# A change to a kernel

A Trainium2 kernel in Tile. Each change is traced through the code before it is run; then its result is given, and at the end why.

## The inputs

From the reference program:

~~~python
D_MODEL = 1024
BATCH = 1
SEQ = 512
DEPTH = 1
N_META = 16
BLOCK = 128
PAD_FRONT = BLOCK - N_META
N_HEADS = 8
QK_NOPE = 64
QK_ROPE = 32
V_DIM = 64
Q_LORA = 256
KV_LORA = 128
ROPE_THETA = 10000.0
ATTN_SCALE = (QK_NOPE + QK_ROPE) ** -0.5
ATTN_WIDTH = N_HEADS * V_DIM
CONV_DIM = 512
CONV_GROUPS = 8
CONV_W = 3
MIX_WIDTH = ATTN_WIDTH + CONV_DIM
IN_COLS = Q_LORA + KV_LORA + QK_ROPE + 3 * CONV_DIM
SPLITS = [Q_LORA, Q_LORA + KV_LORA, Q_LORA + KV_LORA + QK_ROPE,
          Q_LORA + KV_LORA + QK_ROPE + CONV_DIM, Q_LORA + KV_LORA + QK_ROPE + 2 * CONV_DIM]
N_GROUPS = 4
EXPERTS_PER_GROUP = 8
N_EXPERTS = N_GROUPS * EXPERTS_PER_GROUP
TOP_K = 2
D_FF = 256
EPS = 1e-6
NEG_INF = -1e30
kernel_name = "hymba_mla_shortconv_hier_moe"
_drawn_inputs = setup_inputs
def setup_inputs(seed: int = 0) -> dict:
    key = jax.random.key(seed)
    ks = jax.random.split(key, 32)
    f32 = jnp.float32
    def nrm(k, shape, fan_in):
        return jax.random.normal(k, shape, f32) * (fan_in ** -0.5)
    def gain(k, shape):
        return 1.0 + 0.05 * jax.random.normal(k, shape, f32)
    L = DEPTH
    return {
        "x": jax.random.normal(ks[0], (BATCH, SEQ, D_MODEL), f32),
        "positions": jnp.broadcast_to(jnp.arange(SEQ, dtype=jnp.int32), (BATCH, SEQ)),
        "meta_tokens": jax.random.normal(ks[1], (N_META, D_MODEL), f32),
        "pre_mix_norm": gain(ks[2], (L, D_MODEL)),
        "w_in": nrm(ks[3], (L, D_MODEL, IN_COLS), D_MODEL),
        "q_norm": gain(ks[4], (L, Q_LORA)),
        "w_uq": nrm(ks[5], (L, Q_LORA, N_HEADS * (QK_NOPE + QK_ROPE)), Q_LORA),
        "kv_norm": gain(ks[6], (L, KV_LORA)),
        "w_ukv": nrm(ks[7], (L, KV_LORA, N_HEADS * (QK_NOPE + V_DIM)), KV_LORA),
        "conv_w": nrm(ks[8], (L, CONV_W, CONV_DIM), CONV_W),
        "attn_out_norm": gain(ks[9], (L, ATTN_WIDTH)),
        "conv_out_norm": gain(ks[10], (L, CONV_DIM)),
        "w_out": nrm(ks[11], (L, MIX_WIDTH, D_MODEL), MIX_WIDTH),
        "post_mix_norm": gain(ks[12], (L, D_MODEL)),
        "pre_ffn_norm": gain(ks[13], (L, D_MODEL)),
        "w_group_router": nrm(ks[14], (L, D_MODEL, N_GROUPS), D_MODEL),
        "b_group_router": 0.01 * jax.random.normal(ks[15], (L, N_GROUPS), f32),
        "w_expert_router": nrm(ks[16], (L, D_MODEL, N_EXPERTS), D_MODEL),
        "b_expert_router": 0.01 * jax.random.normal(ks[17], (L, N_EXPERTS), f32),
        "w_gate": nrm(ks[18], (L, N_EXPERTS, D_MODEL, D_FF), D_MODEL),
        "w_up": nrm(ks[19], (L, N_EXPERTS, D_MODEL, D_FF), D_MODEL),
        "w_down": nrm(ks[20], (L, N_EXPERTS, D_FF, D_MODEL), D_FF),
        "w_sh_gate": nrm(ks[21], (L, D_MODEL, D_FF), D_MODEL),
        "w_sh_up": nrm(ks[22], (L, D_MODEL, D_FF), D_MODEL),
        "w_sh_down": nrm(ks[23], (L, D_FF, D_MODEL), D_FF),
        "post_ffn_norm": gain(ks[24], (L, D_MODEL)),
    }
def setup_inputs(seed=0):
    import zlib
    import numpy as np
    out = dict(_drawn_inputs(seed))
    spreads = {}
    factors = {'b_group_router': 82.935, 'b_expert_router': 3.627}
    for name, (base, spread) in spreads.items():
        noise = np.random.default_rng([zlib.crc32(name.encode()), seed]).standard_normal(out[name].shape)
        drawn = base * np.exp(spread * noise) if base else spread * noise
        out[name] = __import__('jax').numpy.asarray(drawn.astype(out[name].dtype))
    for name, factor in factors.items():
        out[name] = (out[name] * factor).astype(out[name].dtype)
    return out
~~~

## The kernel

This version passes the check below. Parts that the changes do not touch are left out, as marked.

~~~python
from contextlib import ExitStack
import concourse.bass as bass
import concourse.tile as tile
from concourse import mybir
from concourse.bass import ds
from concourse._compat import with_exitstack
F32 = mybir.dt.float32
F32R = mybir.dt.float32r
BF = mybir.dt.bfloat16
I32 = mybir.dt.int32
AF = mybir.ActivationFunctionType
OP = mybir.AluOpType
AX = mybir.AxisListType
ENG = mybir.EngineType
IOA = bass.IndirectOffsetOnAxis
P = 128
D = 1024
NT = 4
H = 8
SEQ = 512
NMETA = 16
EPS = 1e-6
SCALE = float((64 + 32) ** -0.5)
NE = 32
NP = NE // 2
CAP = 64
BIG = 2048
NEG = -1.0e30
NSLOT = 25
SW = 2056
HLPAIRS = ((0, 0), (0, 1), (1, 0))
INF = float("inf")
NBANK = 8
WARM = 20
AHEAD = 3
OUT_M = 7
K_WO = 1
CONV_FIRST = 10
GLAT = 9.0
W_IDLE = 2.0
LOOK = 3
LAST_EARLY = ()
S_AT = 2
INJ = (3,)
M_BIAS = 5.0
F_ALT = ()
S_GO = 2
P_ROUTER = 0
P_ROUTE = 1
G_POOL = 6
LAT = 0.13
LAT_FROM_PE = 0.28
LAT_TO_PE = 0.2
GROUPS = ((0, 2), (2, 4))
POOL_M = 4
PE_PAIRS = 2
class Progress:
    def __init__(self):
        self.t = dict.fromkeys(("PE", "DVE", "ACT", "POOL", "SP", "DMA"), 0.0)
        self.seen = {}
# ... lines 61 to 74 left out
    def when(self, ap, write=False, eng="PE"):
        name, lo, hi, p0, p1 = self.span(ap)
        t = 0.0
        for a, b, q0, q1, end, w, e in self.seen.get(name, ()):
            if (w or write) and a < hi and lo < b and q0 < p1 and p0 < q1:
                if e != eng:
                    end += LAT_FROM_PE if e == "PE" else LAT_TO_PE if eng == "PE" else LAT
                elif e != "PE" and not write:
                    end += LAT
                t = max(t, end)
        return t
    def mark(self, ap, end, write, eng=None):
        name, lo, hi, p0, p1 = self.span(ap)
        old = self.seen.get(name, [])
        if write:
            old = [r for r in old if not (lo <= r[0] and r[1] <= hi and p0 <= r[2] and r[3] <= p1)]
        self.seen[name] = old[-60:] + [(lo, hi, p0, p1, end, write, eng)]
    def last(self, tile):
        return max([r[4] for r in self.seen.get(tile.name, ())], default=0.0)
    def cost(self, eng, op, outs, ins):
        n = max(q.free_size() for q in outs + ins)
        psum = any(q.space == bass.MemoryType.PSUM for q in outs + ins)
        if eng == "ACT":
            return 0.06 + n / 1200
        if eng == "POOL":
            return 0.13 + n * (0.0008 if op in ("memset", "iota") else 0.0023 if n > 16 else 0.18)
        if op == "reciprocal":
            return 0.06 + n * 0.006
        fast = op in ("tensor_copy", "tensor_scalar", "memset") and not psum
        return 0.065 + n / (1920 if fast else 960)
    def note(self, eng, op, a, k, cost=None):
        def ap(q):
            return hasattr(q, "tensor") and hasattr(q, "ap")
# ... lines 108 to 135 left out
    def __init__(self, real, name, progress):
        self.real, self.name, self.progress = real, name, progress
    def __getattr__(self, op):
        f = getattr(self.real, op)
        def call(*a, **k):
            r = f(*a, **k)
            self.progress.note(self.name, op, a, k)
            return r
        return call
@with_exitstack
def hymba_kernel(ctx: ExitStack, tc: tile.TileContext, xT, xmT, x, meta, cpk, pos, wqkv, wconv, wuq, wukv,
                 wout, we, g_mix, g_ffn, g_post, wr, br, out):
    nc = tc.nc
    cp = ctx.enter_context(tc.tile_pool(name="cp", bufs=1))
    wk = ctx.enter_context(tc.tile_pool(name="wk", bufs=2))
    sl = ctx.enter_context(tc.tile_pool(name="sl", bufs=NSLOT))
    pp = ctx.enter_context(tc.tile_pool(name="pp", bufs=NBANK, space=bass.MemoryType.PSUM))
    dr = ctx.enter_context(tc.tile_pool(name="dr", bufs=1, space=bass.MemoryType.DRAM))
    ctx.enter_context(tc.manual_schedule())
    PR = Progress()
    V, S, G, Y = (Engine(e, n, PR) for e, n in ((nc.vector, "DVE"), (nc.scalar, "ACT"), (nc.gpsimd, "POOL"),
                                                (nc.sync, "SP")))
    T = nc.tensor
# ... lines 159 to 164 left out
    def slot(name, dt=F32):
        assert Slots.avail, (name, list(Slots.have))
        t = sl.tile([P, SW], dt, name=name, tag="w")
        PR.mark(t, Slots.avail.pop(0), True)
        return t
    def pump():
        while Slots.want and len(Slots.avail) >= len(Slots.want[0][0]):
            names, dt, box = Slots.want.pop(0)
            box.extend(slot(n, dt) for n in names)
        while not Slots.want and Slots.queue and len(Slots.avail) > (Slots.keep if Slots.queue[0][3] is None else 1):
            if Slots.queue[0][3] and not Slots.queue[0][3]():
                break
            name, src, n, _ = Slots.queue.pop(0)
            t = slot(f"ld {name}")
            Y.dma_start(t[:, :n] if len(src.shape) == 2 else t[:, :n].rearrange("p (q d) -> p q d", q=2), src)
            Slots.have[name] = t
    def rel(*tiles):
        Slots.avail += [PR.last(t) for t in tiles]
        pump()
    def keep(n):
        Slots.keep = n
        pump()
    def take(names, *tiles):
        Slots.avail += [PR.last(t) for t in tiles]
        r = [slot(n) for n in names]
        pump()
        return r
    def reserve(*names, dt=F32):
        box = []
        Slots.want.append((names, dt, box))
        pump()
        return box
    def got(name):
        if name not in Slots.have:
            raise RuntimeError(f"{name} is not loaded: free {len(Slots.avail)}, keep {Slots.keep}")
        return Slots.have.pop(name)
    banks = []
    held = []
    def done(t):
        if t in held:
            return INF
        r = PR.seen.get(t.name, ())
        w = max([q[4] for q in r if q[5]], default=0.0)
        e = max([q[4] for q in r if not q[5]], default=-1.0)
        return e if e >= w else INF
    def bank(name):
        t = pp.tile([P, 512], F32, name=name, tag="ps")
        if len(banks) >= NBANK:
            old = min(banks, key=done)
            assert done(old) < INF, (name, [b.name for b in banks])
            PR.mark(t, done(old), True)
            banks.remove(old)
        banks.append(t)
        return t
    def small(shape, name, dt=F32, bufs=1):
        return wk.tile(shape, dt, name=name, bufs=bufs)
    work = []
    def spawn(gen, prio):
        work.append([prio, len(work), None, gen])
        work.sort(key=lambda w: w[0])
# ... lines 225 to 243 left out
    def at(*aps):
        return lambda: max(PR.when(a) for a in aps)
    def free_bank(n=1):
        def f():
            if len(banks) + n <= NBANK:
                return 0.0
            return sorted(done(b) for b in banks)[len(banks) + n - NBANK - 1]
        return f
    def room(n):
        return lambda: 0.0 if len(Slots.avail) >= n else INF
    def loaded(*names):
        return lambda: 0.0 if all(n in Slots.have for n in names) else INF
    def flag(d, *names):
        return lambda: 0.0 if all(n in d for n in names) else INF
    def idle(*eng, early=0.5):
        return lambda: max(PR.t[e] for e in eng) - early
    def every(*needs):
        return lambda: max(f() for f in needs)
    def pe(f, cost, o, *ins, **kw):
        f(o, *ins, **kw)
        PR.note("PE", "mm", (o,) + ins, {}, cost)
    def mm(o, l, r, **kw):
        n = r.free_size()
        cost = max(4 * n / 2400, 0.19) if r.dtype == F32 else max(n / 2400, 0.107 if r.dtype == F32R else 0.055)
        pe(T.matmul, cost, o, l, r, **kw)
    def mm3(o, l, r, start=True, stop=True):
        for n, (a, b) in enumerate(HLPAIRS):
            mm(o, l[a], r[b], start=(start and n == 0), stop=(stop and n == 2))
    def cols(o, l, r, n, **kw):
        pe(T.matmul, max(4 * r.free_size() / 2400, 0.19) / n, o, l, r, **kw)
    def tr(o, i, idn=None):
        pe(T.transpose, 0.107, o, i, ident if idn is None else idn)
    def copy(o, i):
        n = o.free_size()
        if max(PR.t["ACT"], PR.t["PE"]) + 0.06 + n / 1200 <= max(PR.t["DVE"], PR.t["PE"]) + 0.065 + n / 960:
            S.activation(o, i, AF.Copy)
        else:
            V.tensor_copy(o, i)
    cv = {"m": 0}
    rt = {}
    t_d = dr.tile([SEQ, D], F32, name="t_d")
    h_d = dr.tile([SEQ, D], F32, name="h_d")
    y_d = dr.tile([2 * SEQ, D], F32, name="y_d")
    XW = 514
    ck = cp.tile([P, cpk.shape[1]], F32, name="ck")
    G_PRE, G_Q, G_KV, G_AO, G_CO, C_W = 0, 8, 10, 11, 15, 19
    posi = cp.tile([P, NT], I32, name="posi")
    mt = slot("mt")
    xmr, xmg = (mt[:, D + i * P:D + (i + 1) * P].rearrange("p (k m) -> p k m", k=8) for i in range(2))
    m1 = slot("m1")
# ... lines 294 to 311 left out
    def queue_load(name, src, n=2048, ok=None):
        Slots.queue.append((name, src, n, ok))
# ... lines 314 to 344 left out
    G.iota(jp, pattern=[[1, P]], base=0, channel_multiplier=-1)
    onesb = cp.tile([P, P], BF, name="onesb")
    V.memset(onesb, 1.0)
    ident = cp.tile([P, P], F32, name="ident")
    V.tensor_scalar(ident, jp, 0.0, None, op0=OP.is_equal)
    identb = cp.tile([P, P], BF, name="identb")
    V.tensor_copy(identb, ident)
    maskb = cp.tile([P, P], BF, name="maskb")
    V.tensor_scalar(maskb, jp, 0.0, NEG, op0=OP.is_gt, op1=OP.mult)
    upb = cp.tile([P, P], BF, name="upb")
    V.tensor_scalar(upb, jp, 0.0, None, op0=OP.is_gt)
    ones = cp.tile([P, 1], F32, name="ones")
    G.memset(ones, 1.0)
    neghalf = cp.tile([P, 16], F32, name="neghalf")
    G.memset(neghalf, -0.5)
    iop = cp.tile([P, P], F32, name="iop")
    G.iota(iop, pattern=[[1, P]], base=0, channel_multiplier=0, allow_small_or_imprecise_dtypes=True)
    offs = cp.tile([P, NT], F32, name="offs")
    G.iota(offs, pattern=[[-P, NT]], base=0, channel_multiplier=0, allow_small_or_imprecise_dtypes=True)
    pcol = cp.tile([P, 1], F32, name="pcol")
    G.iota(pcol, pattern=[[0, 1]], base=0, channel_multiplier=1, allow_small_or_imprecise_dtypes=True)
    tcol = cp.tile([P, NT], F32, name="tcol")
    G.iota(tcol, pattern=[[1, NT]], base=-BIG // P, channel_multiplier=0, allow_small_or_imprecise_dtypes=True)
    invf = cp.tile([P, 16], F32, name="invf")
# ... lines 369 to 371 left out
    sgn = cp.tile([P, NE], F32, name="sgn")
    G.memset(sgn[:, :NP], -1.0)
    G.memset(sgn[:, NP:], 1.0)
    desc = cp.tile([P, NE], F32, name="desc")
    G.iota(desc, pattern=[[-1, NE]], base=NE, channel_multiplier=0, allow_small_or_imprecise_dtypes=True)
    val = cp.tile([P, 2, NT, 2], F32, name="val")
    G.iota(val[:, :, :, 0], pattern=[[0, 2], [P, NT]], base=-BIG, channel_multiplier=1,
           allow_small_or_imprecise_dtypes=True)
    def rstd(o, ssq, invd):
        n = ssq.free_size()
        v = small([P, 16], "rst", bufs=4)
        V.tensor_scalar(v[:, :n], ssq, invd, EPS, op0=OP.mult, op1=OP.add)
        G.tensor_tensor(o, v[:, :n], neghalf[:, :n], op=OP.pow)
    def split_half(raw, q, name, g=None, lo=None):
        t = slot(name, F32R)
        src, hi = raw[:, q * 1024:(q + 1) * 1024], t.bitcast(F32)[:, :1024]
        if g is None:
            S.activation(t[:, :1024], src, AF.Copy)
            lo = lo or (V if PR.t["DVE"] + 1.2 < PR.t["POOL"] + 2.4 else G)
            lo.tensor_tensor(t[:, 1024:2048], src, hi, op=OP.subtract)
        else:
            S.activation(t[:, :1024], src, AF.Copy, scale=g)
            V.scalar_tensor_tensor(t[:, 1024:2048], src, g, hi, op0=OP.mult, op1=OP.subtract)
        return t
    kvs = slot("kvs", F32R)
    xmhl = kvs[:, 1280:1536].rearrange("p (a k m) -> p a k m", a=2, k=8)
    def xk(k, hl):
        return (xh, xl)[hl][k // 4][:, (k % 4) * XW:(k % 4 + 1) * XW]
    def wqk(k, hl):
        return (wqh, wql)[hl][k // 4][:, (k % 4) * 416:(k % 4 + 1) * 416]
# ... lines 402 to 424 left out
    ssc = cp.tile([P, NT], F32, name="ssc")
    rc = cp.tile([P, NT], F32, name="rc")
    conv_w, conv_raw = {}, {}
    def conv_split(m):
        if m % 2 == 0:
            conv_raw[m // 2] = got(f"conv{m // 2}")
        conv_w[m] = split_half(conv_raw[m // 2], m % 2, "cw", lo=None if m >= POOL_M else V)
        if m % 2 == 1:
            rel(conv_raw[m // 2])
    def conv_split_gen():
        for m in range(2, 12):
            yield lambda: (INF if m > cv["m"] + AHEAD or not Slots.avail or
                           (m % 2 == 0 and f"conv{m // 2}" not in Slots.have) else
                           max(PR.t["ACT"] - 0.5, PR.when(Slots.have[f"conv{m // 2}"]) if m % 2 == 0 else 0.0))
            conv_split(m)
# ... lines 440 to 488 left out
    ssx = cp.tile([P, 16], F32, name="ssx")
# ... lines 490 to 495 left out
    r = cp.tile([P, 5], F32, name="r")
# ... lines 497 to 499 left out
    R = e2[:, 0:2 * XW].rearrange("p (a n) -> p a n", a=2)
# ... lines 501 to 513 left out
    def kh(h):
        return kT[h // 4][:, (h % 4) * 512:(h % 4 + 1) * 512]
    def qh(h):
        return qT[h // 4][:, (h % 4) * 512:(h % 4 + 1) * 512]
    def r_gen():
        yield at(r)
        tr(pqm[:, 256:256 + NMETA], r[:NMETA, 4:5].to_broadcast([NMETA, P]), ident[:NMETA, :NMETA])
        pr = bank("pr")
        for t in range(NT):
            tr(pr[:, t * P:(t + 1) * P], r[:, t:t + 1].to_broadcast([P, P]))
        V.tensor_copy(R[:, 0, 0:2], pqm[:, 270:272])
        V.tensor_copy(R[:, 0, 2:514], pr)
        V.tensor_tensor(R[:, 1], R[:, 0], R[:, 0], op=OP.mult)
        cv["R"] = True
    def krot_gen():
        for h in range(1, H):
            yield idle("POOL")
            G.tensor_copy(kh(h)[64:128], kh(0)[64:128])
        cv["krot"] = True
    def low_gen():
# ... lines 534 to 610 left out
        G.affine_select(vm3, vm3, pattern=[[-16, 8], [0, 64]], compare_op=OP.is_ge, fill=0.0, base=0,
                        channel_multiplier=1)
        G.affine_select(vm3, vm3, pattern=[[16, 8], [0, 64]], compare_op=OP.is_ge, fill=0.0, base=15,
                        channel_multiplier=-1)
# ... lines 615 to 632 left out
        PI = 3.1415925
# ... lines 634 to 708 left out
    nmm = cp.tile([P, NT, 8], F32, name="nmm")
    steps = [(c, h) for c in range(NT) for h in range(H)]
    OUTP, stat, PTS, A = {}, {}, {}, {}
    sst = cp.tile([P, NT, 4], F32, name="sst")
    def pt(i):
        return A["p"][:, (i % LOOK) * 512:(i % LOOK) * 512 + (steps[i][0] + 1) * P]
# ... lines 715 to 734 left out
    def ptr(i):
        c, h = steps[i]
        n = (c + 1) * P
        ps = bank("pT")
        for b in range(c + 1):
            tr(ps[:, b * P:(b + 1) * P], pt(i)[:, b * P:(b + 1) * P])
        PTS[i] = A["t"][:, (i % 4) * 512:(i % 4) * 512 + n]
        copy(PTS[i], ps[:, :n])
    def pv(i):
        c, h = steps[i]
        if h == 0:
            OUTP[c] = bank("pO")
        for b in range(c + 1):
            for q in range(2):
                cols(OUTP[c][q * 64:(q + 1) * 64, (h // 2) * P:(h // 2 + 1) * P],
                     vt[0][:, b * 512 + (h + q) * 64:b * 512 + (h + q + 1) * 64], PTS[i + q][:, b * P:(b + 1) * P], 2,
                     start=(h == 0 and b == 0), stop=False, skip_group_check=True)
    def attn_gen():
        yield every(flag(cv, "meta", "krot"), room(4), lambda: 0.0 if cv["m"] >= CONV_FIRST else INF)
        G.memset(sel.bitcast(F32), 0.0)
        for q in range(4):
# ... lines 756 to 758 left out
        A["t"], A["p"] = A["a"], A["b"][:, 0:1536]
        A["ac"], A["m"] = A["b"][:, 1536:2048], m1[:, 1792:1792 + P]
        A["mg"] = [slot("mgh", F32R), slot("mgl", F32R)]
        for i in range(LOOK):
            yield free_bank()
            qk(i)
        for i, (c, h) in enumerate(steps):
            yield every(at(pt(i)), free_bank())
            ptr(i)
            if i + LOOK < len(steps):
                if steps[i + LOOK][1] == H - 1 and steps[i + LOOK][0]:
                    yield flag(cv, ("fin", steps[i + LOOK][0] - 1))
                yield free_bank()
                qk(i + LOOK)
# ... lines 773 to 778 left out
        pv(i - 1)
        rel(*kT, *qT, *vt, A["a"])
        cv["att"] = True
        spawn(finish(NT - 1), 1)
    def finish(c):
        ac, pmT, mg = A["ac"], A["m"], A["mg"]
        yield every(at(ac), free_bank(2))
        pb = bank("prb")
# ... lines 787 to 797 left out
        o = slice(c * 512, (c + 1) * 512)
        S.activation(mg[0][:, o], ac, AF.Copy)
        V.tensor_tensor(mg[1][:, o], ac, mg[0].bitcast(F32)[:, o], op=OP.subtract)
        S.activation(ac, ac, AF.Square)
        V.tensor_reduce(pmT, ac.rearrange("p (i n) -> p n i", i=4), axis=AX.X, op=OP.add)
        spawn(attn_out_gen(c, [m[:, o] for m in mg]), 4)
        yield every(at(pmT), free_bank())
        ps = bank("pas")
# ... lines 806 to 808 left out
        if c == NT - 1:
            rel(A["b"])
            Y.dma_start(wrt, wr)
    wo = {}
    mixs = []
    def out_split_gen():
        for k in (4, 5, 6, 7, 0, 1, 2, 3):
            n = f"out{k // 2}"
            yield every(loaded(n), room(1 if k % 4 else K_WO), idle("ACT", "DVE", early=W_IDLE))
            o = G_AO + k if k < 4 else G_CO + k - 4
            wo[k] = split_half(Slots.have[n], k % 2, "wo", ck[:, o:o + 1])
            if k % 2:
                rel(got(n))
        yield room(2)
        late["gb"], late["x0"] = slot("gb"), slot("x0")
        Y.dma_start(late["gb"][:, :D], g_mix[None, :].to_broadcast([P, D]))
        Y.dma_start(late["gb"][:, D:2 * D], g_ffn[None, :].to_broadcast([P, D]))
        for c in range(2):
            Y.dma_start(tt(c), x[c * P:(c + 1) * P, :])
        yield room(1)
        late["x1"] = slot("x1")
        for c in range(2, NT):
            Y.dma_start(tt(c), x[c * P:(c + 1) * P, :])
        keep(0)
    def mix(c):
        return mixs[c // 2][:, (c % 2) * D:(c % 2 + 1) * D]
    def conv_out_gen():
        yield every(flag(cv, "cv"), flag(wo, 4, 5, 6, 7), room(2))
        mixs.extend(slot(f"mix{i}") for i in range(2))
        yield at(cv["h"], cv["l"], *(wo[k] for k in range(4, 8)))
        for c in range(NT):
            for half in range(2):
                yield free_bank()
                ps = bank("pco")
                for k in range(4):
                    mm3(ps, [cv[a][:, k * 512 + c * P:k * 512 + (c + 1) * P] for a in "hl"],
                        [wo[4 + k][:, b * 1024 + half * 512:b * 1024 + (half + 1) * 512] for b in range(2)],
                        k == 0, k == 3)
                    yield
                yield flag(cv, "rc")
                S.activation(mix(c)[:, half * 512:(half + 1) * 512], ps, AF.Copy, scale=rc[:, c:c + 1])
            cv["co", c] = True
        tTs.extend(take(["tT0", "tT1"], *(wo[k] for k in range(4, 8)), cv["h"], cv["l"]))
    tTs = []
    wrt = m1[:, 0:512]
    lgT = m1[:, 512:1024]
    brt = cp.tile([P, 1], F32, name="brt")
    Y.dma_start(brt, br)
    two = cp.tile([P, 36], F32, name="two")
    V.tensor_tensor(two, ident[:, 0:36], ident[:, 64:100], op=OP.add)
    late = {}
    def tT(k, a, b):
        return tTs[k // 4][:, (k % 4) * 512 + a:(k % 4) * 512 + b]
    def tt(c):
        return late[f"x{c // 2}"][:, (c % 2) * D:(c % 2 + 1) * D]
    def attn_out_gen(c, mg):
        yield every(flag(wo, *range(4)), flag(cv, ("co", c)), flag(late, f"x{c // 2}"))
        if c:
            yield flag(cv, ("done", c - 1))
        yield at(*mg, *(wo[k] for k in range(4)))
        ss = small([P, 4], "ss", bufs=4)
        m = mix(c)
        for half in range(2):
            yield free_bank()
            ps = bank("pao")
            for k in range(4):
                mm3(ps, [mg[a][:, k * P:(k + 1) * P] for a in range(2)],
                    [wo[k][:, b * 1024 + half * 512:b * 1024 + (half + 1) * 512] for b in range(2)], k == 0, k == 3)
                yield
            yield flag(cv, ("fin", c))
            o = slice(half * 512, (half + 1) * 512)
            V.scalar_tensor_tensor(m[:, o], ps, sst[:, c, 0:1], m[:, o], op0=OP.mult, op1=OP.add)
            S.activation(junk[:, :512], m[:, o], AF.Square, accum_out=ss[:, half:half + 1])
            (V if c + half >= G_POOL else G).tensor_tensor(m[:, o], m[:, o], late["gb"][:, o], op=OP.mult)
        cv["done", c] = True
        if c == NT - 1:
            rt["rs"], = take(["rs"], *(wo[k] for k in range(4)), *A["mg"])
        spawn(chain_gen(c, ss), 0 if c == NT - 1 else 1)
    def chain_gen(c, ss):
        gb, m = late["gb"], mix(c)
        yield at(ss)
        V.tensor_tensor(ss[:, 2:3], ss[:, 0:1], ss[:, 1:2], op=OP.add)
        rstd(sst[:, c, 1:2], ss[:, 2:3], 1.0 / D)
        yield at(sst[:, c, 1:2], m)
        V.scalar_tensor_tensor(m, m, sst[:, c, 1:2], tt(c), op0=OP.mult, op1=OP.add)
        S.activation(junk, m, AF.Square, accum_out=ss[:, 3:4])
        Y.dma_start(h_d[c * P:(c + 1) * P, :], m)
        yield at(ss[:, 3:4])
        rstd(sst[:, c, 2:3], ss[:, 3:4], 1.0 / D)
        yield at(sst[:, c, 2:3])
        V.scalar_tensor_tensor(tt(c), m, sst[:, c, 2:3], gb[:, D:2 * D], op0=OP.mult, op1=OP.mult)
        Y.dma_start(t_d[c * P:(c + 1) * P, :], tt(c))
        spawn(router_gen(c), 0 if c == NT - 1 else P_ROUTER)
    def router_gen(c):
        for q in range(2):
            yield every(at(tt(c)), free_bank())
            ps = bank("ptT")
            for k in range(4):
                tr(ps[:, k * P:(k + 1) * P], tt(c)[:, (4 * q + k) * P:(4 * q + k + 1) * P])
            S.activation(tTs[q][:, :2048].rearrange("p (k n) -> p k n", k=4)[:, :, c * P:(c + 1) * P],
                         ps.rearrange("p (k n) -> p k n", k=4), AF.Copy)
        cv["tT", c] = True
        if "lg" not in rt:
            yield free_bank()
            rt["lg"] = bank("plg")
            held.append(rt["lg"])
        yield every(at(*(tT(k, c * P, (c + 1) * P) for k in (0, 4))), free_bank())
        ps = bank("plT")
        for k in range(0, 8, 2):
            for q in range(2):
                cols(ps[q * 64:(q + 1) * 64, :P], wrt[:, (k + q) * 64:(k + q + 1) * 64], tT(k + q, c * P, (c + 1) * P),
                     2, start=k == 0, stop=k == 6)
        o = slice(c * P, (c + 1) * P)
        yield at(ps)
        V.tensor_scalar(lgT[:, o], ps[:, :P], brt, None, op0=OP.add)
        yield at(lgT[:, o])
        mm(rt["lg"][:, c * 36:(c + 1) * 36], lgT[:, o], two, start=True, stop=True)
        cv["lg", c] = True
        if all(("lg", q) in cv for q in (c, c ^ 1)):
            rel(late[f"x{c // 2}"], mixs[c // 2])
        if c == NT - 1:
            rt["xg"], sh["hs"] = take(["xg", "hs"], late["gb"], m1)
    sh = {}
    def acc(c):
        return sh["out"][c // 2][:, (c % 2) * D:(c % 2 + 1) * D]
    def shared_gen():
        yield loaded((NE, 0), (NE, 1))
        w = [got((NE, i)) for i in range(2)]
        for c in range(NT):
            yield flag(cv, ("tT", c))
            yield every(at(*w, *(tT(k, c * P, (c + 1) * P) for k in (0, 4))), free_bank(2))
            ps = bank("psh")
            for g in range(4):
                for k in range(8):
                    o = (k % 4) * 512 + (g % 2) * 256 + (g // 2) * P
                    mm(ps[:, g * P:(g + 1) * P], w[k // 4][:, o:o + P], tT(k, c * P, (c + 1) * P),
                       start=(k == 0), stop=(k == 7))
                    yield
            yield flag(sh, "hs")
            hs_ = sh["hs"]
            S.activation(hs_[:, c * 512:(c + 1) * 512], ps, AF.Copy)
        yield flag(cv, ("lg", NT - 1))
        rel(*w, *tTs)
        yield flag(sh, "silu")
        hs = hs_[:, :2048].rearrange("p (c f g n) -> p c f g n", c=NT, f=2, g=2)
        for f in range(2):
            S.activation(hs[:, :, f, 0], hs[:, :, f, 0], AF.Silu)
            V.tensor_tensor(hs[:, :, f, 1], hs[:, :, f, 1], hs[:, :, f, 0], op=OP.mult)
        yield every(loaded((NE, 2)), flag(sh, "go"))
        wd = got((NE, 2))
        sh["out"] = reserve("sho0", "sho1")
        yield lambda: 0.0 if len(sh["out"]) == 2 else INF
        yield at(hs_, wd)
        for c in range(NT):
            for half in range(2):
                yield free_bank(2)
                ps = bank("psd")
                for f in range(2):
                    mm(ps, hs[:, c, f, 1], wd[:, half * 1024 + f * 512:half * 1024 + (f + 1) * 512],
                       start=f == 0, stop=f == 1)
                copy(acc(c)[:, half * 512:(half + 1) * 512], ps)
        rel(hs_, wd)
        sh["done"] = True
    rowp = cp.tile([P, 2, NT], F32, name="rowp")
    rowb = cp.tile([P, 2, NT], F32, name="rowb")
    cnt = cp.tile([P, NE], F32, name="cnt")
    idx = cp.tile([P, NP], I32, name="idx")
    sidx = cp.tile([P, NP], I32, name="sidx")
    tok = cp.tile([P, NT, NP], F32, name="tok")
    wgt = cp.tile([P, NP], F32, name="wgt")
    sel = cp.tile([P, SEQ], F32R, name="sel")
    def route():
        yield flag(rt, "rs", "lg")
        rs, pos_ = rt["rs"], [0]
        oh = rt["oh"] = rs.bitcast(BF)[:, 3840:3840 + 2 * NT * NE].rearrange("p (k c e) -> p k c e", k=2, c=NT)
        def tmp(*shape, dt=F32):
            n, w = 1, 2 if dt == BF else 1
            for q in shape:
                n *= q
            v = (rs.bitcast(BF) if dt == BF else rs)[:, w * pos_[0]:w * pos_[0] + n]
            pos_[0] += n // w
            assert pos_[0] <= 1920
            d = "abcd"[:len(shape)]
            return v if len(shape) == 1 else v.rearrange(f"p ({' '.join(d)}) -> p {' '.join(d)}",
                                                         **dict(zip(d, shape[:-1])))
        d4 = desc[:, NE - 4:NE]
        ohp = [tmp(P, dt=BF) for q in range(8)]
        ohj = tmp(2, NT, NP)
        mvn, mvw = tmp(2, NT, 2, NP, dt=BF), tmp(2, NT, 4, NP, dt=BF)
        wp, wr_, low = tmp(3, 2 * NT, dt=BF), tmp(2 * NT), tmp(NP)
        m4, gw, dd = tmp(NT), tmp(NT), tmp(NT)
        pps = ptb = None
        for a, b in GROUPS:
            yield flag(cv, ("lg", b - 1))
            if b == NT:
                yield flag(rt, "xg")
                G.memset(rt["xg"], 0.0)
            c, n, at0 = slice(a, b), b - a, pos_[0]
            lg = rt["lg"][:, :NT * 36].rearrange("p (c e) -> p c e", c=NT)
            lgg, lge = lg[:, c, 0:4], lg[:, c, 4:36]
            def eq(o, src, m, op=OP.is_equal, by=None):
                k = src.shape[2]
                if n == 1 and by is None:
                    V.tensor_scalar(o[:, 0], src[:, 0], m, None, op0=op)
                elif n == 1:
                    V.scalar_tensor_tensor(o[:, 0], src[:, 0], m, by, op0=op, op1=OP.mult)
                else:
                    V.tensor_tensor(o, src, m[:, :, None].to_broadcast([P, n, k]), op=op)
                    if by is not None:
                        V.tensor_tensor(o, o, by[:, None, :].to_broadcast([P, n, k]), op=OP.mult)
            def best(e, x, src, m, by):
                V.tensor_reduce(m, src, axis=AX.X, op=OP.max)
                eq(e, src, m, by=by)
                V.tensor_reduce(x, e, axis=AX.X, op=OP.max)
            wait = (lambda: None) if b == NT else (lambda: idle("DVE"))
            yield wait()
            e4, pen, x = tmp(n, 4), tmp(n, 4), tmp(n)
            me, es, mx1, mx2 = tmp(n, NE), tmp(n, NE), tmp(n), tmp(n)
# ... lines 1027 to 1053 left out
            if b == NT:
                held.remove(rt["lg"])
                rt["exp"] = True
            yield wait()
            ohs, pos = tmp(2, n, NE), tmp(2, n, NE)
# ... lines 1059 to 1078 left out
            if b == NT:
                V.tensor_scalar(low, ptb[:, :NP], float(BIG), None, op0=OP.add)
                V.scalar_tensor_tensor(idx, ptb[:, NP:2 * NP], float(P), low, op0=OP.mult, op1=OP.add)
                xg.extend(rt["xg"][:, q * D:(q + 1) * D] for q in range(2))
                for j in range(2):
                    gather(j)
# ... lines 1085 to 1119 left out
        overflow_tables()
        rel(rs)
    xg, ov, fin = [], {}, {}
    def gather(j):
        G.indirect_dma_start(out=xg[j % 2], out_offset=None, in_=t_d, in_offset=IOA(ap=idx[:, j:j + 1], axis=0),
                             bounds_check=SEQ - 1, oob_is_err=False)
    def xpose(src, dst):
        for q in range(2):
            ps = bank("pxt")
            for k in range(4):
                tr(ps[:, k * P:(k + 1) * P], src[:, (4 * q + k) * P:(4 * q + k + 1) * P])
            S.activation(dst[:, q * 512:(q + 1) * 512], ps, AF.Copy)
    def hidden(ps, w, sg, hd):
        S.activation(sg, ps[:, :256], AF.Silu)
        V.scalar_tensor_tensor(hd, sg, w, ps[:, 256:], op0=OP.mult, op1=OP.mult)
    def hidden_t(hd, ht):
        ps = bank("pht")
        for f in range(2):
            tr(ps[:, f * P:(f + 1) * P], hd[:, f * P:(f + 1) * P])
        S.activation(ht, ps[:, :256], AF.Copy)
    HALF = [slice(half * 512, (half + 1) * 512) for half in range(2)]
    def y_out(ps, y, o):
        S.activation(y[:, o], ps, AF.Copy)
        V.tensor_tensor(y[:, D + o.start:D + o.stop], ps, y.bitcast(F32)[:, o], op=OP.subtract)
    def combine(y, sel, o, c, first=False):
        ps = bank("pcb")[:, :o.stop - o.start]
        for a in range(2):
            mm(ps, sel[:, c * P:(c + 1) * P], y[:, a * D + o.start:a * D + o.stop], start=a == 0, stop=a == 1)
        t = acc(c)[:, o]
        if first:
            copy(t, ps)
        else:
            V.tensor_tensor(t, ps, t, op=OP.add)
    def col2(ps, l, r, start, stop):
        for q in range(2):
            cols(ps[q * 64:(q + 1) * 64], l[:, q * 64:(q + 1) * 64], r[q], 2, start=start, stop=stop)
    def overflow_tables():
        rs = rt["rs"]
        nt = rs[:, 0:NE]
        t1 = rs[:, NE:2 * NE]
        inc = [rs[:, (2 + q) * NE:(3 + q) * NE] for q in range(2)]
        V.tensor_scalar(nt, cnt, float(CAP), None, op0=OP.is_gt)
        for q in range(1, 4):
# ... lines 1163 to 1172 left out
        novf = cp.tile([P, 1], I32, name="novf")
        V.tensor_copy(novf, src[:, NE - 1:NE])
        it = rs[:, 4 * NE:4 * NE + 16]
        V.tensor_copy(it, iop[:, 0:16])
        a3 = rs[:, 256:768].rearrange("p (i e) -> p i e", i=16)
        b3 = rs[:, 768:1280].rearrange("p (i e) -> p i e", i=16)
        itb = it[:, :, None].to_broadcast([P, 16, NE])
        V.tensor_tensor(a3, itb, base[:, None, :].to_broadcast([P, 16, NE]), op=OP.is_ge)
        V.tensor_tensor(b3, itb, src[:, None, :].to_broadcast([P, 16, NE]), op=OP.is_lt)
        V.tensor_tensor(a3, a3, b3, op=OP.mult)
        V.tensor_tensor(a3, a3, iop[:, None, 0:NE].to_broadcast([P, 16, NE]), op=OP.mult)
        ef = rs[:, 1280:1296]
        V.tensor_reduce(ef, a3, axis=AX.X, op=OP.add)
        eid = cp.tile([P, 16], I32, name="eid")
        V.tensor_copy(eid, ef)
        code = cp.tile([P, 8], F32, name="code")
        o3 = rs[:, 1296:1552].rearrange("p (q e) -> p q e", q=8)
        V.tensor_tensor(o3, rt["oh"].rearrange("p k c e -> p (k c) e"), base[:, None, :].to_broadcast([P, 8, NE]),
                        op=OP.mult)
        V.tensor_reduce(code, o3, axis=AX.X, op=OP.add)
        pk8 = rs[:, 1560:1568]
        V.tensor_scalar(pk8, rowb.rearrange("p k c -> p (k c)"), 2.0, 1.0 - 2 * CAP, op0=OP.mult, op1=OP.add)
        V.tensor_mul(pk8, pk8, rowp.rearrange("p k c -> p (k c)"))
        V.scalar_tensor_tensor(code, code, 128.0, pk8, op0=OP.mult, op1=OP.add)
        V.tensor_scalar(code, code, float(1 - CAP), None, op0=OP.add)
        g8 = rs[:, 1552:1560]
        V.tensor_scalar(g8, pk8, float(CAP), None, op0=OP.is_ge)
        V.tensor_mul(code, code, g8)
        V.tensor_scalar(code, code, -1.0, None, op0=OP.add)
        ov.update(novf=novf, eid=eid, code=code)
    def overflow():
        n = nc.values_load(ov["novf"][0:1, 0:1], min_val=0, max_val=16)
        with tc.If(n > 0):
            with tc.For_i(0, n, 1) as i:
                overflow_tile(i)
            post_again()
    def overflow_tile(i):
# ... lines 1210 to 1227 left out
        V.tensor_scalar(ov["code"], ov["code"], -128.0, None, op0=OP.add)
        G.indirect_dma_start(out=xgo, out_offset=None, in_=t_d, in_offset=IOA(ap=io, axis=0),
                             bounds_check=SEQ - 1, oob_is_err=False)
        for c in range(NT):
# ... lines 1232 to 1244 left out
        for half in range(2):
            y_out(pd[half], rt["ys"], HALF[half])
        for half in range(2):
            for c in range(NT):
                combine(rt["ys"], sel, HALF[half], c)
        rel(*w, lx, lzf)
    def post_again():
        gp, tm = fin["gp"], fin["tm"]
        ss, rf = small([P, 2 * NT], "oss"), small([P, NT], "rf")
        jk = rt["jk"]
        for q in range(2):
            Y.dma_start(tm[q][:, :2 * D].rearrange("p (q d) -> p q d", q=2),
                        h_d[q * 256:(q + 1) * 256, :].rearrange("(q p) d -> p q d", p=P))
        for c in range(NT):
            for q in range(2):
                S.activation(jk, acc(c)[:, HALF[q]], AF.Square, accum_out=ss[:, q * NT + c:q * NT + c + 1])
        V.tensor_tensor(ss[:, :NT], ss[:, :NT], ss[:, NT:], op=OP.add)
        rstd(rf, ss[:, :NT], 1.0 / D)
        for c in range(NT):
            h = tm[c // 2][:, c % 2 * D:(c % 2 + 1) * D]
            G.tensor_tensor(acc(c), acc(c), gp[:, :D], op=OP.mult)
            V.scalar_tensor_tensor(h, acc(c), rf[:, c:c + 1], h, op0=OP.mult, op1=OP.add)
            Y.dma_start(out[c * P:(c + 1) * P, :], h)
    def pairs_gen():
        box = reserve("wk")
        yield lambda: 0.0 if box else INF
        rt["wk"] = wk_ = box[0]
        rt["jk"] = wk_.bitcast(BF)[:, 3584:3584 + 512]
        yb, ys, box = None, None, reserve("yb")
        xt_ = wk_[:, :D]
        sg, hd, ht = (wk_[:, D + q * 256:D + (q + 1) * 256] for q in range(3))
        yield every(at(xg[0]), free_bank(2))
        xpose(xg[0], xt_)
        gather(2)
        first = NP - PE_PAIRS
        for j, es in enumerate(pairs):
            ps = None
            for i in range(2):
                yield every(loaded(*((e, i) for e in es)), free_bank())
                w = [got((e, i)) for e in es]
                yield at(*w, xt_)
                if ps is None:
                    ps = bank("pgu")
                for k in range(4):
                    col2(ps, xt_[:, (4 * i + k) * P:(4 * i + k + 1) * P],
                         [w[q][:, k * 512:(k + 1) * 512] for q in range(2)], i + k == 0, i + k == 4)
                rel(*w)
            hidden(ps, wgt[:, j:j + 1], sg, hd)
            sh["silu"] = True
            if j == 0:
                yield lambda: 0.0 if box else INF
                yb, box = box[0], None
            if j == S_GO:
                sh["go"] = True
            if j == first:
                box = reserve("ys", dt=F32R)
                rel(yb)
                yield lambda: 0.0 if box else INF
                rt["ys"] = ys = box[0]
            if j > first:
                yield flag(sh, "done")
                for c in range(NT):
                    yield every(at(ys), free_bank())
                    combine(ys, sel, HALF[0], c)
            yield every(at(hd), free_bank())
            hidden_t(hd, ht)
            if j > first:
                for c in range(NT):
                    yield free_bank()
                    combine(ys, sel, HALF[1], c)
            if j >= first:
                V.tensor_tensor(sel.rearrange("p (c n) -> p c n", c=NT), iop[:, None, :].to_broadcast([P, NT, P]),
                                tok[:, :, j:j + 1].to_broadcast([P, NT, P]), op=OP.is_equal)
            if j + 1 < NP:
                yield every(at(xg[(j + 1) % 2]), free_bank(2))
                xpose(xg[(j + 1) % 2], xt_)
            if j + 3 < NP:
                gather(j + 3)
# ... lines 1323 to 1328 left out
            for half in range(2):
                ps = down(half, ht, [t[:, half * D:(half + 1) * D] for t in w])
                if j >= first:
                    y_out(ps, ys, HALF[half])
                else:
                    o = yb[:, j % 2 * D:(j % 2 + 1) * D][:, HALF[half]]
                    if half:
                        V.tensor_copy(o, ps)
                    else:
                        S.activation(o, ps, AF.Copy)
            rel(*w)
            if j < first:
                send(j, yb[:, j % 2 * D:(j % 2 + 1) * D])
            if j == first - 1:
                cv["sent"] = True
    def send(j, y):
        G.indirect_dma_start(out=y_d, out_offset=IOA(ap=sidx[:, j:j + 1], axis=0), in_=y, in_offset=None,
                             bounds_check=2 * SEQ - 1, oob_is_err=False)
    def down(half, ht, w):
        ps = bank("pdn")
        for f in range(2):
            col2(ps, ht[:, f * P:(f + 1) * P], [w[q][:, f * 512:(f + 1) * 512] for q in range(2)], f == 0, f == 1)
        return ps
    def last_gen(es):
        ys, ht = rt["ys"], rt["wk"][:, D + 512:D + 768]
        ss, rf = small([P, 2 * NT], "ssf"), small([P, NT], "rf")
        var = small([P, 2 * NT], "var")
        tm = reserve("tm0", "tm1")
        yield every(loaded("gp"), flag(sh, "done"), lambda: 0.0 if len(tm) == 2 else INF)
        gp = got("gp")
        fin.update(gp=gp, tm=tm)
        for c in range(NT):
            yield loaded(f"kk{c}")
            kk = got(f"kk{c}")
            for k in range(2):
                V.tensor_tensor(acc(c), acc(c), kk[:, k * D:(k + 1) * D], op=OP.add)
            rel(kk)
        yield every(loaded(*((e, 2) for e in es)), free_bank(2))
        w = [got((e, 2)) for e in es]
        yield at(*w, ht)
        for half in range(2):
            y_out(down(half, ht, [t[:, half * D:(half + 1) * D] for t in w]), ys, HALF[half])
        rel(*w)
        yield loaded("hb0", "hb1")
        hb = [got("hb0"), got("hb1")]
        def tmc(c, o=slice(0, D)):
            return tm[c // 2][:, c % 2 * D:(c % 2 + 1) * D][:, o]
        def post(c, pa):
            a = [pa[q] if pa else acc(c)[:, HALF[q]] for q in range(2)]
            v, rc_ = var[:, 2 * c:2 * c + 2], rf[:, c:c + 1]
            for q in range(2):
                yield at(a[q])
                k = 2 * c + q
                S.activation(rt["jk"], a[q], AF.Square, accum_out=ss[:, k:k + 1])
                t = max(PR.when(a[q], eng="DVE"), PR.t["DVE"]) + 0.6, max(PR.when(a[q], eng="POOL"), PR.t["POOL"]) + 1.3
                (V if pa or t[0] + M_BIAS < t[1] else G).tensor_tensor(tmc(c, HALF[q]), a[q], gp[:, HALF[q]], op=OP.mult)
# ... lines 1385 to 1401 left out
        for c in range(NT):
            pa = []
            for half in range(2):
                o = HALF[half]
                if c in INJ:
# ... lines 1407 to 1409 left out
                    mm(pa[half], ident, acc(c)[:, o], start=True, stop=False)
                yield every(at(ys[:, o], ys[:, D + o.start:D + o.stop]), free_bank())
                if c in INJ:
                    for q in range(2):
                        mm(pa[half], sel[:, c * P:(c + 1) * P], ys[:, q * D + o.start:q * D + o.stop], start=False,
                           stop=q == 1)
                else:
                    combine(ys, sel, o, c)
            spawn(post(c, pa), 4)
    spawn(r_gen(), 0)
# ... lines 1420 to 1430 left out
def _layout(i):
    import numpy as np
    def cols(w):
        k, n = w.shape
        return np.ascontiguousarray(w.reshape(k // 128, 128, n).transpose(1, 0, 2).reshape(128, -1))
    def feat(g):
        return g.reshape(-1, 128).T
# ... lines 1438 to 1450 left out
    o["wqkv"] = cols(w_in[:, :416])
    gb, gc, xi = (w_in[:, 416 + 512 * n:928 + 512 * n] for n in range(3))
    tiles = [cols(w[:, f * 128:(f + 1) * 128]) for f in range(4) for w in (gc, xi, gb)]
    o["wconv"] = np.ascontiguousarray(np.stack([np.concatenate(tiles[2 * n:2 * n + 2], axis=1) for n in range(6)]))
# ... lines 1455 to 1479 left out
_ORDER = ["xT", "xmT", "x", "meta", "cpk", "pos", "wqkv", "wconv", "wuq", "wukv", "wout", "we", "g_mix", "g_ffn",
          "g_post", "wr", "br"]
def kernel(**inputs):
# ... lines 1483 to 1490 left out
    for name in _ORDER:
        arrays[f"in_{name}_dram"] = lay[name]
        args.append(nc.dram_tensor(f"in_{name}_dram", lay[name].shape, _mybir.dt.from_np(lay[name].dtype),
                                   kind="ExternalInput").ap())
    args.append(nc.dram_tensor("out_0_dram", (SEQ, D), _mybir.dt.float32, kind="ExternalOutput").ap())
# ... lines 1496 to 1500 left out
~~~

## The check

Each version is built for the chip and then run in the instruction-level simulator with its race detector on. The run must end, and the outputs must be finite and agree with the reference within bounds. A version can fail by a data race, a semaphore race, a deadlock, NaN or inf, wrong values, a read of memory that it has not written, or a refusal by the build. The simulator fills memory that was never written with NaN and refuses most reads of bytes that still belong to an earlier tile. Tile gives a tile its slot at its first write; tiles of one tag take their slots in the order in which the code first writes them, while other ready work may be reordered; a deadlock over slots is found when the kernel is built.

## Change 1, to the kernel above

~~~diff
--- before.py
+++ after.py
@@ -882,7 +882,8 @@
             (V if c + half >= G_POOL else G).tensor_tensor(m[:, o], m[:, o], late["gb"][:, o], op=OP.mult)
         cv["done", c] = True
         if c == NT - 1:
-            rt["rs"], = take(["rs"], *(wo[k] for k in range(4)), *A["mg"])
+            rt["rs"], rt["xg"], rt["wk"], rt["yb"], sh["hs"] = take(["rs", "xg", "wk", "yb", "hs"],
+                                                                    *(wo[k] for k in range(4)), *A["mg"])
         spawn(chain_gen(c, ss), 0 if c == NT - 1 else 1)
     def chain_gen(c, ss):
         gb, m = late["gb"], mix(c)
@@ -892,12 +893,13 @@
         yield at(sst[:, c, 1:2], m)
         V.scalar_tensor_tensor(m, m, sst[:, c, 1:2], tt(c), op0=OP.mult, op1=OP.add)
         S.activation(junk, m, AF.Square, accum_out=ss[:, 3:4])
-        Y.dma_start(h_d[c * P:(c + 1) * P, :], m)
+        S.dma_start(h_d[c * P:(c + 1) * P, :], m)
         yield at(ss[:, 3:4])
         rstd(sst[:, c, 2:3], ss[:, 3:4], 1.0 / D)
+        if c == NT - 1:
+            G.memset(rt["xg"], 0.0)
         yield at(sst[:, c, 2:3])
         V.scalar_tensor_tensor(tt(c), m, sst[:, c, 2:3], gb[:, D:2 * D], op0=OP.mult, op1=OP.mult)
-        Y.dma_start(t_d[c * P:(c + 1) * P, :], tt(c))
         spawn(router_gen(c), 0 if c == NT - 1 else P_ROUTER)
     def router_gen(c):
         for q in range(2):
@@ -907,6 +909,8 @@
                 tr(ps[:, k * P:(k + 1) * P], tt(c)[:, (4 * q + k) * P:(4 * q + k + 1) * P])
             S.activation(tTs[q][:, :2048].rearrange("p (k n) -> p k n", k=4)[:, :, c * P:(c + 1) * P],
                          ps.rearrange("p (k n) -> p k n", k=4), AF.Copy)
+            if q == 0:
+                S.dma_start(t_d[c * P:(c + 1) * P, :], tt(c))
         cv["tT", c] = True
         if "lg" not in rt:
             yield free_bank()
@@ -927,7 +931,7 @@
         if all(("lg", q) in cv for q in (c, c ^ 1)):
             rel(late[f"x{c // 2}"], mixs[c // 2])
         if c == NT - 1:
-            rt["xg"], sh["hs"] = take(["xg", "hs"], late["gb"], m1)
+            rel(late["gb"], m1)
     sh = {}
     def acc(c):
         return sh["out"][c // 2][:, (c % 2) * D:(c % 2 + 1) * D]
@@ -999,10 +1003,7 @@
         m4, gw, dd = tmp(NT), tmp(NT), tmp(NT)
         pps = ptb = None
         for a, b in GROUPS:
-            yield flag(cv, ("lg", b - 1))
-            if b == NT:
-                yield flag(rt, "xg")
-                G.memset(rt["xg"], 0.0)
+            yield flag(cv, *(("lg", q) for q in range(a, b)))
             c, n, at0 = slice(a, b), b - a, pos_[0]
             lg = rt["lg"][:, :NT * 36].rearrange("p (c e) -> p c e", c=NT)
             lgg, lge = lg[:, c, 0:4], lg[:, c, 4:36]
@@ -1266,11 +1267,8 @@
             V.scalar_tensor_tensor(h, acc(c), rf[:, c:c + 1], h, op0=OP.mult, op1=OP.add)
             Y.dma_start(out[c * P:(c + 1) * P, :], h)
     def pairs_gen():
-        box = reserve("wk")
-        yield lambda: 0.0 if box else INF
-        rt["wk"] = wk_ = box[0]
+        wk_, yb, ys, box = rt["wk"], rt["yb"], None, None
         rt["jk"] = wk_.bitcast(BF)[:, 3584:3584 + 512]
-        yb, ys, box = None, None, reserve("yb")
         xt_ = wk_[:, :D]
         sg, hd, ht = (wk_[:, D + q * 256:D + (q + 1) * 256] for q in range(3))
         yield every(at(xg[0]), free_bank(2))
@@ -1291,9 +1289,6 @@
                 rel(*w)
             hidden(ps, wgt[:, j:j + 1], sg, hd)
             sh["silu"] = True
-            if j == 0:
-                yield lambda: 0.0 if box else INF
-                yb, box = box[0], None
             if j == S_GO:
                 sh["go"] = True
             if j == first:
~~~

### Trace

1. The diff, hunk by hunk.
- Hunk 1, `attn_out_gen` at c = 3: `take` creates five tag `"w"` tiles (`rs`, `xg`, `wk`, `yb`, `hs`) instead of one, releasing `wo[0..3]` and the two `A["mg"]` tiles.
- Hunk 2, `chain_gen`: the `h_d` store moves from the SP queue to the ACT queue, `G.memset(rt["xg"], 0.0)` is added for c = 3, and the `t_d` store is removed.
- Hunk 3, `router_gen`: the `t_d` store is issued from ACT after the q = 0 copy.
- Hunk 4, `router_gen` at c = 3: `take(["xg", "hs"], ...)` becomes `rel(late["gb"], m1)`.
- Hunk 5, `route`: it waits for both `("lg", q)` flags of the group, and the `xg` wait and memset go.
- Hunks 6 and 7, `pairs_gen`: `wk` and `yb` come from `rt`, and both `reserve` calls and their waits go.

2. Does `take` find five entries? It adds 4 + 2 = 6 entries to `Slots.avail`, five `slot` calls pop five, and `assert Slots.avail` holds each time. One entry is left for `pump()`, where five were left before.

3. Are the released tiles finished in trace order? The `mm3` calls on `wo[k]` and `mg` for c = 3 stand above the `take`. `yield flag(cv, ("done", c - 1))` puts c = 0..2 before that. All six tiles have had their last access traced.

4. Slot count in the kernel's own books. `keep(0)` lets `pump` spend every spare entry on queued loads. At the `take`: +6, -5, and one load. At `router_gen` pair release: `x0`, `mix0` give +2, and `x1`, `mix1` give +2. At c = 3 `rel(late["gb"], m1)` gives +2, all spent on loads. The old code loaded 5 + 2 + 2, took `xg`/`hs` from `gb`/`m1`, and then reserved `wk` and `yb` later. The new code loads 1 + 2 + 2 + 2 and reserves nothing. The total of tiles is the same; only the order of creation differs.

5. Do tiles created but not yet written cause a slot cycle? Tile gives a slot at the first write, and tiles of tag `"w"` are first written in code order. The first writes are `rs` in `route`, `xg` in `chain_gen(3)`, `hs` in `shared_gen`, `wk` at `xpose(xg[0], xt_)`, and `yb` at the first down copy for j = 0. Loads created after the `take` are written earlier than `wk` and `yb`. The books count `wk` and `yb` from the `take` onward, so at every trace point the written, unreleased tiles are a subset of the 25 counted. Each first write therefore finds a slot whose previous tile had its last access traced earlier, so the wait points backward in trace order. This holds as long as each `rel` follows the last traced use, which is tested for `gb` and `m1` in step 6.

6. `rel(late["gb"], m1)` at c = 3. `gb` is read in `chain_gen(c)` for all c, and `m1` holds `wrt` and `lgT`, read in `router_gen(c)`. The old `take` released the same two tiles at this line and wrote `xg` into the count soon after. If `router_gen(2)` were still running, the written count could exceed 25 in either version. The release of `x1`/`mix1` needs both `("lg", 2)` and `("lg", 3)`, whichever comes last. `router_gen(3)` has priority 0, as do the others through `P_ROUTER = 0`, and `chain_gen(3)` starts a full 24-matmul block after `chain_gen(2)`. The scheduler `run` is left out, so the order of the two is not shown. Even out of order, a new load only waits for `m1`'s Tile release, and `router_gen(2)` reads `tt(2)`, `tTs` and `m1`, none of which depends on a load. The SP queue no longer carries the `t_d` and `h_d` stores, so a waiting load cannot block them through that queue.

7. Is `hs` written too early? `yield flag(sh, "hs")` now clears at the `take` rather than at `router_gen(3)`. `S.activation(hs_[:, c*512:(c+1)*512], ps, AF.Copy)` writes columns 0..511 for c = 0 and 1536..2047 for c = 3, all before the Silu reads. In the kernel's own books its slot comes from the `wo`/`mg` releases, whose last readers are PE matmuls and which do not wait on this ACT copy. While waiting, `shared_gen` holds one `psh` bank, now for a shorter time.

8. The moved memset. `rt["xg"]` is set before `spawn(chain_gen(c, ss), ...)`, so the key exists. It is a GpSimd write to SBUF, which is legal. It covers the whole [128, 2056] tile, so rows that `gather(0)` and `gather(1)` skip under `oob_is_err=False` read as 0. Its Pool neighbours are the `pow` of `rstd` on `sst` and `rst`, which are other tiles. The memset is traced before `("lg", 3)`, and `gather(0)` and `gather(1)` in `route` come after that flag, so Tile records the write-after-write on `xg`.

9. The ACT-queue DMAs. The Trainium skill, "DMA: Bandwidth & Descriptors", states that a DMA issued from ACT is HWDGE like SP, and that cast and accumulate need GpSimd. Both stores are F32 to F32, SBUF to DRAM, 128 partitions by 1024 elements. That page also warns that the same queue does not order two DMAs. The readers of `t_d` are Pool-queue gathers, so they were never on the writer's queue, and they rely on the completion wait Tile draws from the `t_d` tile history.

10. Is all of `t_d` written before the first gather is traced? Rows c*128..(c+1)*128 are stored at q = 0 of `router_gen(c)`, before `cv["lg", c]`. Group (0, 2) waits for lg 0 and lg 1, and group (2, 4) waits for lg 2 and lg 3. The gathers stand under `b == NT`, so rows 0..511 have all been traced as written. The store reads `tt(c)` after the `V.scalar_tensor_tensor` write in `chain_gen`, and before the `rel` of `x{c//2}`.

11. `h_d`. The store of `m` follows its write and precedes `cv["lg", c]`. The loads `hb0` and `hb1` are queued in left-out lines and sit late in the queue; fewer early free slots do not bring them forward. `post_again` reads `h_d` at the end.

12. Starvation at trace time. `shared_gen` needs `(NE, 0)` and `(NE, 1)`, and then frees four tiles at `rel(*w, *tTs)`. Seven loads come from step 4 without depending on it. The pair loop needs two weight tiles at a time and returns them with `rel(*w)`. With no `wk`/`yb` entries in `Slots.want`, loads are not held back. The queue order and `ok` conditions are left out.

13. `pairs_gen` names. `box` starts as None and is first set at j == first = 14 by `reserve("ys", dt=F32R)`. `wk` and `yb` are F32 under `take`, as they were under `reserve`. `yb[:, j % 2 * D:...]` is written by both halves before `send`. `xt_`, `sg`, `hd` and `ht` are each written before they are read. `rt["jk"]` is a write-only view. The spawn of `pairs_gen` is left out; `rt["exp"]` is set in `route` after `flag(rt, "rs", "lg")`, by which time `wk` and `yb` exist.

14. Weighing. No printed line shows a fault. The riskiest new access is the gather's read of `t_d` after the later, ACT-issued store, and it is closed by `yield flag(cv, *(("lg", q) for q in range(a, b)))`. The remaining risk is a slot deadlock or a stall in the left-out scheduler with four slots claimed earlier, which steps 5 and 12 make unlikely. The version should pass.

Verdict before the run: it passes the check (chance of passing: 72 in 100).

### Result

The version passed the check.

## Why change 1 passed

A near version read memory that it had not written, or went out of bounds:

~~~text
RuntimeError: Attempt to read data for psum tensor plg_2135 (id: 153) accessed memory that's potentially conflicting with
  - pao_2082 (line 211, id: 149)
~~~

From that version to this one:

~~~diff
--- before.py
+++ after.py
@@ -1004,5 +1004,5 @@
         pps = ptb = None
         for a, b in GROUPS:
-            yield flag(cv, ("lg", b - 1))
+            yield flag(cv, *(("lg", q) for q in range(a, b)))
             c, n, at0 = slice(a, b), b - a, pos_[0]
             lg = rt["lg"][:, :NT * 36].rearrange("p (c e) -> p c e", c=NT)
~~~

The weakest place is `route`'s read of the PSUM tile `plg`. Each `router_gen(c)` writes only its own 36 columns, through `mm(rt["lg"][:, c * 36:(c + 1) * 36], ...)`, and then sets `cv["lg", c]`. `route` reads `lg[:, c, ...]` with `c = slice(a, b)`: columns 0..71 for group (0, 2) and 72..143 for group (2, 4).

The rule comes from the code and the message: both blocks must be traced as written before the read, or the bytes still belong to the bank's earlier tile. `yield flag(cv, *(("lg", q) for q in range(a, b)))` ensures this in any generator order.

The near version waits only for `("lg", b - 1)`. Its message shows a read of `plg_2135` conflicting with `pao_2082`, an earlier `"ps"` tile. The group is not named. Likely `router_gen(3)` overtook `router_gen(2)`, since `chain_gen(3)` is spawned with priority 0 and `chain_gen(2)` with 1, leaving columns 72..107 unwritten.

The original kernel has the same weak wait. No printed line there orders block a before block b - 1; its `flag(rt, "xg")` also depends only on `router_gen(3)`. It was likely protected only by the order that the left-out `run` produced. The chip was not run.

The trace in hindsight. The trace named the right line for a different access. Steps 10 and 14 credit the two-flag wait with covering the `t_d` gathers, which it does, but no step traces `route`'s read of `plg`, where the near version failed.



Step 6 left the order of `router_gen(2)` and `router_gen(3)` open. Its "24-matmul block" (2 × 4 × 3) is counted correctly but guarantees no order, and the near version shows that routers of one group can finish out of order. Steps 6, 11, 12 and 13 rested on left-out lines. The pass settles the slot-deadlock and starvation doubts of steps 5, 12 and 14 for this build.

To carry over. When a change shifts the timing of generators that each fill one slice of a shared tile, check that the reader waits for the flag of every slice it reads, not only the highest-numbered one, unless a printed line orders the writers.
